# A change to a kernel

A Trainium2 kernel in raw Bass. Each change is traced through the code before it is run; then its result is given, and at the end why.

## The inputs

From the reference program:

~~~python
D_MODEL = 1024
BATCH = 1
SEQ = 256
DEPTH = 1
CHUNK = 64
EPS = 1e-6
N_BRANCH = 2
CONV_DIM = D_MODEL
CONV_WIDTH = 3
SSM_EXPAND = 2
D_SSM = SSM_EXPAND * D_MODEL
SSM_HEAD_DIM = 64
SSM_HEADS = D_SSM // SSM_HEAD_DIM
SSM_GROUPS = 8
SSM_STATE = 128
SSM_CONV_WIDTH = 4
SSM_CONV_DIM = D_SSM + 2 * SSM_GROUPS * SSM_STATE
DT_MIN = 1e-3
DT_MAX = 1e-1
D_FF = 4 * D_MODEL
N_MOD = 6
HEAD_DIM = 64
FOX_HEADS = 8
DIFF_HEADS = 4
FOX_WIDTH = FOX_HEADS * HEAD_DIM
DIFF_WIDTH = DIFF_HEADS * 2 * HEAD_DIM
MIX_WIDTH = FOX_WIDTH + DIFF_WIDTH
IN_WIDTH = 3 * FOX_WIDTH + FOX_HEADS + 3 * DIFF_WIDTH
D_FF_2 = ((8 * D_MODEL // 3 + 255) // 256) * 256
BLOCK_Q = 128
_drawn_inputs = setup_inputs
def setup_inputs(seed=0):
    out = dict(first_inputs(seed))
    for name, value in second_inputs(seed + 1).items():
        if name != "x":
            out[name + "_2"] = value
    return out
def setup_inputs(seed=0):
    import zlib
    import numpy as np
    out = dict(_drawn_inputs(seed))
    spreads = {}
    factors = {'ssm_conv_b': 8.0,
     'd_skip': 7.037,
     'ssm_norm_w': 3.275,
     'ln1_g_2': 8.0,
     'ln2_g_2': 8.0,
     'b_f_2': 8.0,
     'fox_qk_g_2': 8.0,
     'diff_qk_g_2': 8.0,
     'diff_lam_2': 3.197,
     'diff_norm_g_2': 26.428}
    for name, (base, spread) in spreads.items():
        noise = np.random.default_rng([zlib.crc32(name.encode()), seed]).standard_normal(out[name].shape)
        drawn = base * np.exp(spread * noise) if base else spread * noise
        out[name] = __import__('jax').numpy.asarray(drawn.astype(out[name].dtype))
    for name, factor in factors.items():
        out[name] = (out[name] * factor).astype(out[name].dtype)
    return out
~~~

## The kernel

This version passes the check below. Parts that the changes do not touch are left out, as marked.

~~~python
from contextlib import ExitStack
import numpy as np
import concourse.bass as bass
from concourse import mybir
F32 = mybir.dt.float32
F32R = mybir.dt.float32r
I32 = mybir.dt.int32
ALU = mybir.AluOpType
ACT = mybir.ActivationFunctionType
AX_X = mybir.AxisListType.X
P = 128
T = 256
TT = T // P
D = 1024
KB = D // P
CW = 256
NB = CW // P
DSSM = 2 * D
HEADS = 32
GROUPS = 8
HD = 64
DFF1 = 4 * D
DFF2 = 2816
EPS = 1e-6
NEG = -1.0e30
LAM_INIT = 0.2
# ... lines 27 to 32 stand in the diff
class Step:
    def __init__(self, kind, j, part, kts, cols, act, kt0=0, k=0, nk=1):
        self.kind, self.j, self.part, self.kts, self.cols = kind, j, part, kts, cols
        self.act, self.kt0, self.k, self.nk = act, kt0, k, nk
        self.tokens_out = kind in ("fv", "dv")
        self.last = k == nk - 1
        self.g = None
        self.group = 1
        self.banks = None
        self.full = kts * cols == KB * CW
        self.tile = None
def plan():
    steps = []
    def add(kind, j, w, r0, rows, c0, cols, act, kt0=0, k=0, nk=1):
        steps.append(Step(kind, j, (w, r0, rows, c0, cols), rows // P, cols, act, kt0, k, nk))
    w_in = "w_in"
    GL, CB, CC, CX, Z, XBC = 0, 2 * D, 3 * D, 4 * D, 5 * D, 5 * D + DSSM
    for j in range(16):
        add("xbc", j, w_in, 0, D, XBC + (2 * j + 16) % 32 * P, CW, U1)
    for j in range(4):
        add("cc", j, w_in, 0, D, CC + j * CW, CW, U1)
        add("cx", j, w_in, 0, D, CX + j * CW, CW, U1)
        add("cb", j, w_in, 0, D, CB + j * CW, CW, U1)
    def gated_conv(j):
        add("gc", j, w_in, 0, D, GL + j * CW, CW, U1)
        add("co", j, "w_conv_out", 0, D, j * CW, CW, YC)
    for j in range(2):
        gated_conv(j)
    for j in range(8):
        add("z", j, w_in, 0, D, Z + j * CW, CW, U1)
# ... lines 63 to 76 left out
    for kind, j, c0 in (("dq", 0, 1544), ("dk", 0, 2056), ("fg", 0, 1536), ("dq", 1, 1800), ("dk", 1, 2312),
# ... lines 78 to 82 left out
    for j in range(DFF2 // CW):
        add("gt", j, "w_gate_2", 0, D, j * CW, CW, U4)
        add("u2", j, "w_up_2", 0, D, j * CW, CW, U4)
    for j in range(4):
        for k, rows in enumerate((D, D, DFF2 - 2 * D)):
            add("d2", j, "w_down_2", k * D, rows, j * CW, CW, HID2, k * KB, k, 3)
# ... lines 89 to 96 left out
    for n, s in enumerate(steps):
        if s.kind in ("xbc", "up", "dq", "o2", "gt") and s.j == 0:
# ... lines 99 to 103 left out
    for n, s in enumerate(steps):
# ... lines 105 to 108 left out
        for nb in range(NB):
            at = spare.get(n, [])
            if nb < len(at) and at[nb]:
                s.banks.append(at[nb])
            else:
                s.banks.append(f"acc{turn % NACC}")
# ... lines 115 to 117 left out
        if s.group == 2:
            spare[n + 1] = [None, {"dq": "M2", "o2": "M3"}.get(s.kind, "M0")]
        if s.kind == "dq" and s.j == 0:
# ... lines 121 to 137 left out
        at += len(v)
    at = 0
    for name in ("conv_w", "ssm_norm_w", "final_norm", "ln1_g_2", "ln2_g_2", "ssm_conv_b"):
        v = w[name].reshape(-1, P)
        rows[1, at:at + len(v)] = v
        at += len(v)
    for name in ("fox_qk_g_2", "diff_qk_g_2"):
        v = w[name][0]
        rows[1, at:at + 2, 0:HD] = v
        rows[1, at:at + 2, HD:P] = v
        at += 2
    rows[1, at:at + 1] = w["diff_norm_g_2"]
    rows[2] = w["ssm_conv_w"].reshape(P, P)
    cols = rows.transpose(2, 0, 1).reshape(P, 3 * P)
    vec = np.concatenate([w[name].reshape(-1) for name in ("dt_bias", "a_log", "d_skip", "b_f_2", "diff_lam_2")])
    return np.concatenate([cols, np.broadcast_to(vec, (P, N_VEC))], axis=1)
def build(nc, a, out):
    steps = plan()
    NS = len(steps)
    first = {}
    for n, s in enumerate(steps):
        first.setdefault((s.kind, s.j, s.k), n)
    start_of = {}
    for n, s in enumerate(steps):
        start_of.setdefault(s.kind, n)
    QK_ORDER = [(s.kind, s.j) for s in steps if s.kind in ("dq", "dk", "fq", "fk")]
    X0, C0, Z0, I0 = (start_of[k] for k in ("xbc", "cc", "z", "dq"))
    SCAN0 = C0 + 1
    SOFT_AT = X0 + 5
# ... lines 167 to 180 stand in the diff
    PV_AT = {20: (0,), 21: (1,), 22: (2,), 23: (3,), 25: (4, 5), 26: (6, 7), 27: (8, 9), 28: (10, 11)}
    FG = start_of["fg"]
    LO_NB = 1
    last_slots = range(NB * 13, NB * 13 + 3)
    stream = [("ada", 0), ("ada", 1), ("ada", 2), ("ada", 3), ("step", 0), ("ada", 4), ("ada", 5), ("step", 1),
              ("ada", 6), ("ada", 7), ("step", 2), ("step", 3), ("dt", 0)]
    for n in range(4, NS):
        stream.append(("step", n))
        for m in col_at.get(n - 4, ()):
            stream.append(("col", m))
    with ExitStack() as ctx, ExitStack() as programs:
        def sb(name, shape, dt=F32, stack=ctx):
            return stack.enter_context(nc.sbuf_tensor(name, shape, dt))
        sems = {}
        class Sems:
            def __call__(self, name):
                if name not in sems:
                    sems[name] = ctx.enter_context(nc.semaphore(name))
                return sems[name]
        S = Sems()
        raw = sb("raw", [P, NRAW, KB, CW])
        w_hi = sb("w_hi", [P, NHL, KB, CW], F32R)
        w_lo = sb("w_lo", [P, NHL, KB, CW], F32R)
        sb("stagger", [P, STAGGER // 4])
        uh = sb("uh", [P, KB, T], F32R)
        ul = sb("ul", [P, KB, T], F32R)
        arena = ExitStack()
        xs = sb("xs", [P, 16, T], F32, arena)
        bct = sb("bct", [P, 16, T], F32, arena)
        xdt = sb("xdt", [P, TT, DSSM], F32, arena)
# ... lines 211 to 225 left out
        v = sb("v", [P, TT, D], F32, arena)
# ... lines 227 to 254 left out
        tri = sb("tri", [P, T])
        mask_st = sb("mask_st", [P, P])
        mask_r = sb("mask_r", [P, P], F32R)
        ident_r = sb("ident_r", [P, P], F32R)
        pick = sb("pick", [P, HEADS], F32R)
        mask_ts = sb("mask_ts", [P, 3 * P])
        dist_ts = sb("dist_ts", [P, 3 * P])
        eps = sb("eps", [P, 2])
        eps_ones = sb("eps_ones", [P, P])
        fr = sb("fr", [P, NF, T])
        stg = sb("stg", [P, 2, T + 3])
        cv = sb("cv", [P, 2, T])
        cct = sb("cct", [P, 2, T])
        gt = sb("gt", [P, 2, T])
        sq = sb("sq", [P, 4, T])
        rt = sb("rt", [P, 2, T])
        exb = sb("exb", [P, 3 * P])
        arena = ExitStack()
        cum_t = sb("cum_t", [P, 3 * P], F32R, arena)
        arena.close()
        maps = sb("maps", [P, 3 * 2 * 3 * P])
        seg, ex, sc = (maps[:, i * 6 * P:(i + 1) * 6 * P].rearrange("p (a b) -> p a b", b=3 * P) for i in range(3))
        colw = sb("colw", [P, 2, D])
        nmx = sb("nmx", [P, 2, 2])
        qr = rt[:, :, :].rearrange("p a b -> p (a b)")
        qt = sc[:, :, :].rearrange("p a b -> p (a b)")[:, 0:2 * T]
        rs = sb("rs", [P, 4, 2])
        rr = sb("rr", [P, 4, 2])
        EX = [ex[:, 0, :], ex[:, 1, :]] + [t_[:, :, :].rearrange("p a b -> p (a b)")[:, 0:3 * P] for t_ in (gt, cct)]
        EXS = [ex[:, 0, :], ex[:, 1, :], exb[:, :], qr[:, 0:3 * P]]
        dtr = cct[:, :, :].rearrange("p a b -> p (a b)")[:, 0:6 * TT * HEADS]\
            .rearrange("p (a b) -> p a b", b=TT * HEADS)
        dt_sb = sb("dt_sb", [P, TT, HEADS])
        dta = sb("dta", [P, TT, 2 * HEADS])
        nac = sb("nac", [P, TT, HEADS])
        hb = par_all[:, 3 * P:3 * P + 3 * HEADS].rearrange("p (a b) -> p a b", b=HEADS)
        nega = sb("nega", [P, HEADS])
        dsk = sb("dsk", [P, HEADS // 2])
        bf = par_all[:, 3 * P + 3 * HEADS:3 * P + 3 * HEADS + 8]
        lamw = par_all[:, 3 * P + 3 * HEADS + 8:3 * P + N_VEC].rearrange("p (a b) -> p a b", b=HD)
        fcum = sb("fcum", [P, TT, 8])
        acc = [ctx.enter_context(nc.psum_tensor(f"acc{i}", [P, 512], F32)) for i in range(NACC)]
        M0, M1, M2, M3, M4 = (ctx.enter_context(nc.psum_tensor(f"m{i}", [P, 512], F32)) for i in range(5))
        Z_BANK = [(M1, "M1"), (M2, "M2"), (M3, "M3"), (M0, "M0")]
        BANK = {f"acc{i}": b for i, b in enumerate(acc)} | {"M0": M0, "M1": M1, "M2": M2, "M3": M3, "M4": M4}
        PV_BANK = ["M4"] * 4 + ["M4", "M1", "M2", "M0"]
        ln_cols, ada_b = par[:, 0, 0:16], par[:, 0, 16:112]
        conv_w, norm_w, final_w = par[:, 1, 0:24], par[:, 1, 24:40], par[:, 1, 40:48]
        ln2_cols, ssm_b, qk_gain, dn_gain = par[:, 1, 48:64], par[:, 1, 64:96], par[:, 1, 96:100], par[:, 1, 100:101]
        ssm_w = par[:, 2, :]
        SH = [mod[:, 0:8], mod[:, 24:32], None, mod[:, 48:56], mod[:, 72:80]]
        SCL = [mod[:, 8:16], mod[:, 32:40], None, mod[:, 56:64], mod[:, 80:88]]
        GATE = [mod[:, 16:24], mod[:, 40:48], mod[:, 64:72], mod[:, 88:96]]
        LN = [ln_cols[:, 0:8], ln_cols[:, 8:16], None, ln2_cols[:, 0:8], ln2_cols[:, 8:16]]
        NORM_U = [U1, U2, None, U3, U4]
        NEG_LAM = small[:, 0:1]
        def dest(i):
            for base, hi, lo, n0 in ((HID2, hidh, hidl, 0), (U4, uh, ul, 0), (MX, mxh, mxl, None), (U3, uh, ul, 0),
                                     (HID, hidh, hidl, 0), (U2, uh, ul, 0), (MG, ych, ycl, 0), (YS, ysh, ysl, 0),
                                     (YC, ych, ycl, 0), (U1, uh, ul, 0)):
                if i >= base:
                    b = i - base
                    if n0 is None:
                        b = (b + 4) % 8
                    return hi[:, b, :], lo[:, b, :]
# ... lines 320 to 332 left out
        def drained(s, nb):
            i = NB * s.j + nb
            if s.kind in ("dq", "dk", "fq", "fk"):
                return "qk_raw", NB * QK_ORDER.index((s.kind, s.j)) + nb + 1
            return {
# ... lines 338 to 341 left out
                "d2": ("x_ready", 4 * KB + i + 1), "up": ("f_ready", HID + i + 1), "gt": ("silu_g", i + 1),
# ... lines 343 to 365 left out
        def split_late(n):
            return I0 <= n < start_of["o2"]
# ... lines 368 to 370 left out
        for s_ in steps:
            unfinished.append(unfinished[-1] + (not s_.last))
# ... lines 373 to 379 left out
        def _(sp):
# ... lines 381 to 383 left out
            for item in stream:
                kind, n = item
                if kind == "col":
                    if n == C2COL:
# ... lines 388 to 413 left out
        def _(pool):
# ... lines 415 to 429 left out
            for i, o in enumerate((0, HD)):
# ... lines 431 to 453 left out
            for i, o in enumerate((0, HEADS)):
# ... lines 455 to 487 left out
            for n in range(NS):
                s = steps[n]
                for nb in range(NB):
                    if split_late(n):
                        attn_slot(NB * (n - I0) + nb)
                    if s.kind == "cb":
                        lo_part(YC + NB * s.j + nb)
                    q = NB * (n - SCAN0) + nb
                    if 0 <= q < HEADS:
                        pool.wait_ge(S("exp_done"), q + 1)
                        pool.wait_ge(S("sc_done"), q // 4 + 1)
                        pool.tensor_tensor(EXS[q % 4], EXS[q % 4], sc[:, q // 4 % 2, :], ALU.mult).then_inc(S("mul_done"), 1)
                zs = n - Z0
                if 1 <= zs < 9:
                    k = 2 * (zs % 2)
                    pool.wait_ge(S("zsq"), NB * zs)
                    pool.tensor_tensor(sq[:, k, :], sq[:, k, :], sq[:, k + 1, :], ALU.add).then_inc(S("zpair"), 1)
                if 0 <= zs < 8:
                    for nb in range(NB):
                        b = NB * zs + nb
                        pool.wait_ge(S("sz_done"), b + 1)
                        pool.wait_ge(S("yadd_done"), b + 1)
                        pool.tensor_tensor(xs[:, b, :], xs[:, b, :], gt[:, nb, :], ALU.mult).then_inc(S("yz_done"), 1)
                for b in z_blocks(zs):
                    lo_part(YS + b)
                if s.kind == "so" and s.last:
                    for nb in range(NB):
                        lo_part(MG + NB * s.j + nb)
                for kind, norm in (("wo", 1), ("dn", 2), ("o2", 4)):
                    if s.kind == kind and s.last:
                        for nb in range(NB):
                            if 1 <= NB * s.j + nb < KB - 1:
                                add_squares(norm, NB * s.j + nb)
                if s.kind == "up" and s.j == 0:
                    for i in range(U2, HID):
                        lo_part(i)
                if s.kind == "up":
                    for nb in range(NB):
                        lo_part(HID + NB * s.j + nb)
# ... lines 527 to 533 stand in the diff
                if s.kind == "fv" and s.j == 1:
                    for at in last_slots:
                        attn_slot(at)
                if s.kind == "gt" and s.j == 0:
                    for i in range(U4, HID2):
                        lo_part(i)
                if s.kind == "u2":
                    for nb in range(NB):
                        lo_part(HID2 + NB * s.j + nb)
        @block.scalar
        def _(act):
            def split_hi(n):
                s = steps[n]
                wait_raw(act, n)
                if n - NHL >= NAT:
                    wait_step(act, n - NHL)
                act.activation(w_hi[:, n % NHL, 0:s.kts, 0:s.cols], raw_of(n), ACT.Copy)\
                   .then_inc(S("hi_ready"), 1)
            def hi_part(i, shift=None):
                hi, _ = dest(i)
                x = fr[:, i % NF, :]
                act.wait_ge(S("f_ready"), i + 1)
                if shift is None:
                    act.activation(hi, x, ACT.Copy).then_inc(S("act_hi"), 1)
                else:
                    act.activation(hi, x, ACT.Identity, bias=shift)
                    act.activation(x, x, ACT.Identity, bias=shift).then_inc(S("act_hi"), 1)
            def x_square(n, b):
                if n == 0:
                    act.wait_ge(S("x_in"), 16)
# ... lines 564 to 598 left out
            def log1p_exp_parts(w, z, k):
                act.wait_ge(S(("dt_z", "fg_z")[k]), 1)
                link(act.activation(w[:, 0, :], z, ACT.Abs))
                act.activation(w[:, 1, :], w[:, 0, :], ACT.Exp, scale=-1.0).then_inc(S("sp_e"), 1)
                act.wait_ge(S("sp_w"), k + 1)
                act.activation(w[:, 3, :], w[:, 2, :], ACT.Ln).then_inc(S("sp_ln"), 1)
# ... lines 605 to 616 left out
            for b in range(KB):
                if b == KB - 1:
                    split_hi(2)
# ... lines 620 to 667 left out
            for n in range(NS):
                s = steps[n]
                if 3 <= n < NS - 2 and not split_late(n):
                    split_hi(n + 2)
# ... lines 672 to 692 left out
                for nb in range(NB):
                    bank = BANK[s.banks[nb]]
                    ps, free = bank[:, 0:T], S(drained(s, nb)[0])
                    takes = s.last and s.kind in ("xbc", "cc", "gc", "z", "gs", "up", "dq", "dk", "fq", "fk", "fv",
                                                  "dv", "gt")
# ... lines 698 to 712 left out
                    if s.kind in ("gc", "gs"):
# ... lines 714 to 718 left out
                        act.activation(gt[:, nb, :], ps, ACT.Sigmoid).then_inc(free, 1)
                    if s.kind == "z":
# ... lines 721 to 725 left out
                        act.activation(gt[:, nb, :], ps, ACT.Silu).then_inc(free, 1)
                    if s.kind == "up":
# ... lines 728 to 730 left out
                        act.activation(gt[:, nb, :], ps, ACT.Relu).then_inc(S("relu"), 1)
                    if s.kind == "gt":
# ... lines 733 to 735 left out
                        act.activation(gt[:, nb, :], ps, ACT.Silu).then_inc(free, 1)
                    if s.kind in ("dq", "dk", "fq", "fk"):
                        b = {"dq": 0, "dk": 4, "fq": 8, "fk": 12}[s.kind] + NB * s.j + nb
# ... lines 739 to 746 left out
                    if nb == 0 and prev in ("dq", "dk", "fq", "fk"):
# ... lines 748 to 754 left out
                        fb = (i + 16) % 32
                        dst = xs[:, fb, :] if fb < 16 else bct[:, fb - 16, :]
                        act.wait_ge(S("conv_done"), i + 1)
                        act.activation(dst, cv[:, i % 2, :], ACT.Silu).then_inc(S("silu_done"), 1)
                    if takes and pending:
                        hi_part(pending.pop())
                    base = {"cb": YC, "so": MG, "up": HID, "u2": HID2}.get(s.kind)
                    if base is not None and s.last:
                        pending.append(base + NB * s.j + nb)
                    for kind, norm in (("wo", 1), ("dn", 2), ("o2", 4)):
                        if s.kind == kind and s.last:
                            x_square(norm, NB * s.j + nb)
                    q = NB * (n - SCAN0) + nb
                    if 0 <= q < HEADS:
                        if q % 4 == 0:
                            g = q // 4
                            act.wait_ge(S("scores"), g + 1)
                            if g == 0:
                                act.wait_ge(S("pc"), N_CONST)
                            if g >= 2:
                                act.wait_ge(S("mul_done"), 4 * (g - 1))
                            act.activation(sc[:, g % 2, :], M3[:, 0:3 * P], ACT.Copy).then_inc(S("sc_done"), 1)
                        if q == 0:
                            act.wait_ge(S("nac_done"), 1)
                        act.wait_ge(S("bc_done"), q + 1)
                        if q >= 4:
                            act.wait_ge(S("y_done"), q - 3)
                        bank = (M1, M2)[q % 2]
                        act.activation(EXS[q % 4][:, 0:T], bank[:, 0:T], ACT.Exp, bias=nac[:, 0, q:q + 1])
                        act.activation(EXS[q % 4][:, T:T + P], bank[:, T:T + P], ACT.Exp, bias=nac[:, 1, q:q + 1])\
# ... lines 785 to 792 stand in the diff
                        act.wait_ge(S("dt_mm"), 1)
                        act.activation(gt[0:HEADS, 0, :], M0[0:HEADS, 0:T], ACT.Copy).then_inc(S("dt_t"), 1)
# ... lines 795 to 801 stand in the diff
                    if n == SOFT_AT + 2 and nb == 0:
                        act.wait_ge(S("ac_done"), 1)
# ... lines 804 to 810 stand in the diff
                if s.kind == "wo" and s.j == 3:
                    x_norm(1)
                if s.kind == "dn" and s.j == 3 and s.last:
                    x_norm(2)
                if s.kind == "fv" and s.j == 1:
                    for at in last_slots:
                        attn_slot(at)
                if s.kind == "o2" and s.j == 3:
                    x_norm(4)
        @block.tensor
        def _(pe):
            free = {}
            def take(bank):
                if bank in free:
                    pe.wait_ge(S(free[bank][0]), free[bank][1])
            pe.wait_ge(S("pc"), N_FIRST)
            def x_sum(n):
                take("M4")
                if n:
                    take("M3")
                if n == 0:
                    for i in range(KB):
                        pe.wait_ge(S("xsq"), i + 1)
                        pe.matmul(M4[:, 0:T], ones[:, :], sq[:, i % 4, :], start=(i == 0), stop=(i == KB - 1))\
                          .then_inc(S("xsum_done"), 1)
                else:
                    last = sq[:, square_at(n, KB - 1) % 4, :]
                    pe.wait_ge(S("sq_added"), added_at(n, KB - 2) + 1)
                    pe.matmul(M4[:, 0:T], ones[:, :], rt[:, 0, :], start=True, stop=False)
                    if n == 2:
# ... lines 841 to 872 left out
            def product_part(n, nb, i):
# ... lines 874 to 899 left out
                for j, (l, r) in enumerate(pairs):
# ... lines 901 to 965 left out
            def x_transpose(i):
# ... lines 967 to 970 left out
                for t in range(TT):
# ... lines 972 to 974 left out
            def attn_slot(at):
                if at in S_AT:
# ... lines 977 to 982 left out
                    if fox:
                        pe.wait_ge(S("fcum_done"), 2)
                        pe.wait_ge(S("fcum_zero"), 1)
                        for r, bank in enumerate((M1, M2)):
# ... lines 987 to 1006 left out
                if group:
# ... lines 1008 to 1012 left out
                    for t, (o, n_) in enumerate(((0, T), (P, P))):
# ... lines 1014 to 1027 left out
            for n in range(NS):
                s = steps[n]
                for nb in range(NB):
                    products(n, nb)
                    if n == SOFT_AT + 2 and nb == 0:
                        pe.wait_ge(S("dta_done"), 1)
                        take("M3")
                        for t in range(TT):
                            o = M3[:, t * HEADS:(t + 1) * HEADS]
                            if t:
                                pe.matmul(o, ones[:, :], dta[:, 0, 0:HEADS], start=True, stop=False)
                            pe.matmul(o, tri[:, 0:P], dta[:, t, 0:HEADS], start=(t == 0), stop=True)
                        pe.matmul(M3[0:2 * HEADS, T:2 * T], dta[:, 0, :], tri[:, :], start=True, stop=False)
                        pe.matmul(M3[0:2 * HEADS, T + P:2 * T], dta[:, 1, :], tri[:, 0:P], start=False, stop=True)\
                          .then_inc(S("ac_done"), 1)
                        free["M3"] = ("cum_done", 1)
                    zs = n - Z0
                    slot = NB * (n - X0) + nb
                    if 18 <= slot < 34:
                        x_transpose(slot - 18)
                    if 0 <= NB * (n - SCAN0) + nb < HEADS + 2:
                        scan_slot(NB * (n - SCAN0) + nb)
                    if nb == 0 and n and steps[n - 1].kind in ("dq", "dk", "fq", "fk"):
                        take("M0")
                        pe.wait_ge(S("qsq"), NB * (jq + 1))
                        jq += 1
                        pe.matmul(M0[:, :], blk64[:, :], sq[:, 2:4, :].rearrange("p a b -> p (a b)"), start=True, stop=True)\
                          .then_inc(S("qsum_done"), 1)
                        free["M0"] = ("qsum_read", jq)
                    if split_late(n):
                        attn_slot(NB * (n - I0) + nb)
                    if n == 3 and nb == 1:
                        pe.wait_ge(S("dt_lo"), 1)
                        take("M0")
                        for i in range(KB):
                            for j, (w, x) in enumerate(((dt_hi, uh), (dt_hi, ul), (dt_lo, uh))):
                                ins = pe.matmul(M0[0:HEADS, 0:T], w[:, i, :], x[:, i, :], start=(i == 0 and j == 0),
                                                stop=(i == KB - 1 and j == 2))
                        ins.then_inc(S("dt_mm"), 1)
                    if n == 4 and nb == 1:
                        pe.wait_ge(S("dt_t"), 1)
                        for t in range(TT):
                            ins = pe.transpose(M0[:, T + t * HEADS:T + (t + 1) * HEADS], gt[0:HEADS, 0, t * P:(t + 1) * P],
# ... lines 1071 to 1083 stand in the diff
                            o = M4[:, t * 8:(t + 1) * 8]
                            if t:
                                pe.matmul(o, ones[:, :], dta[:, 0, 0:8], start=True, stop=False)
                            pe.matmul(o, tri[:, 0:P], dta[:, t, 0:8], start=(t == 0), stop=True)
                        pe.matmul(M4[0:2 * HEADS, T:2 * T], dta[:, 0, :], tri[:, :], start=True, stop=False)
                        pe.matmul(M4[0:2 * HEADS, T + P:2 * T], dta[:, 1, :], tri[:, 0:P], start=False, stop=True)\
                          .then_inc(S("fc_done"), 1)
                        free["M4"] = ("fcum_done", 2)
                zs = n - Z0
                if 1 <= zs < 9:
                    g = zs - 1
                    bank, name = Z_BANK[g // 2]
                    if g % 2 == 0:
                        take(name)
                    if g in (0, 2):
                        pe.wait_ge(S("exp_done"), HEADS)
                    pe.wait_ge(S("zpair"), zs)
                    pe.matmul(bank[:, g % 2 * T:(g % 2 + 1) * T], ones[:, :], sq[:, 2 * (zs % 2), :], start=True, stop=True)\
                      .then_inc(S("zsum_done"), 1)
                    free[name] = ("f_ready", YS + 4 * (g // 2 + 1))
                if s.kind == "wo" and s.j == 3:
                    x_sum(1)
                    keep_busy(7)
                if s.kind == "dn" and s.j == 3 and s.last:
                    x_sum(2)
                    keep_busy(7)
                if s.kind == "fv" and s.j == 1:
                    for at in last_slots:
                        attn_slot(at)
                if s.kind == "o2" and s.j == 3:
# ... lines 1114 to 1116 left out
        def _(dve):
# ... lines 1118 to 1149 left out
            def softplus(w, z, k, sign):
                dve.wait_ge(S("sp_e"), k + 1)
                link(dve.tensor_scalar(w[:, 2, :], w[:, 1, :], 1.0, None, ALU.add))
                dve.tensor_scalar(w[:, 4, :], w[:, 2, :], -1.0, None, ALU.add).then_inc(S("sp_w"), 1)
                dve.wait_ge(S("sp_w"), k + 1)
                link(dve.tensor_tensor(w[:, 4, :], w[:, 1, :], w[:, 4, :], ALU.subtract))
                link(dve.reciprocal(w[:, 0, :], w[:, 2, :]))
                link(dve.tensor_tensor(w[:, 4, :], w[:, 4, :], w[:, 0, :], ALU.mult))
                dve.wait_ge(S("sp_ln"), k + 1)
                link(dve.tensor_tensor(w[:, 4, :], w[:, 4, :], w[:, 3, :], ALU.add))
                link(dve.tensor_scalar(w[:, 0, :], z, sign, 0.0, ALU.mult, ALU.max))
                link(dve.tensor_tensor(w[:, 4, :], w[:, 4, :], w[:, 0, :], ALU.add))
# ... lines 1162 to 1234 left out
                            slope = 2.0 ** (-8.0 * (m // 2 + 1) / 4)
                            link_l(dve.scalar_tensor_tensor(L, dist_ts[:, :], slope, bank[:, 0:3 * P], ALU.mult, ALU.add), m)
                        else:
                            f = m - 8
                            dve.scalar_tensor_tensor(L[:, 0:P], bank[:, 0:P], fcum[:, 0, f:f + 1], mask_ts[:, 0:P],
                                                     ALU.add, ALU.add)
                            link_l(dve.scalar_tensor_tensor(L[:, P:3 * P], bank[:, P:3 * P], fcum[:, 1, f:f + 1],
                                                            mask_ts[:, P:3 * P], ALU.add, ALU.add), m)
                        dve.tensor_reduce(nmx[:, b, 0:1], L[:, 0:P], AX_X, ALU.max, negate=True)
                        dve.tensor_reduce(nmx[:, b, 1:2], L[:, P:3 * P], AX_X, ALU.max, negate=True)\
                           .then_inc(S("mx_done"), 1)
            def link_l(ins, m):
                ins.then_inc(S("l_done"), 1)
                dve.wait_ge(S("l_done"), m + 1)
            jq = 0
            for n in range(NS):
                s = steps[n]
                if n + 2 < NS and not split_late(n) and s.kind != "xbc":
                    split_lo(n + 2)
                if n == MOD1_AT:
                    dve.wait_ge(S("col_sum"), 40 - NB * NA0)
                    make_gain(1)
                if n == MOD2_AT:
                    dve.wait_ge(S("col_sum"), 48 - NB * NA0)
                if s.kind == "o2" and s.j == 0:
                    dve.wait_ge(S("col_sum"), 72 - NB * NA0)
                if s.kind == "d2" and s.j == 0 and s.k == 0:
                    dve.wait_ge(S("col_sum"), NCOL)
                for nb in range(NB):
# ... lines 1264 to 1270 stand in the diff
                                          bf.unsqueeze(1).to_broadcast([P, TT, 8]), ALU.add).then_inc(S("fg_z"), 1)
                    if s.kind == "xbc":
                        i = NB * s.j + nb
                        fb = (i + 16) % 32
                        dve.wait_ge(S("cv_init"), i + 1)
                        for tap in (2, 1, 0):
                            o = 3 - tap
                            ins = dve.scalar_tensor_tensor(cv[:, i % 2, o:T], ps[:, 0:T - o],
                                                           ssm_w[:, 32 * tap + fb:32 * tap + fb + 1], cv[:, i % 2, o:T],
                                                           ALU.mult, ALU.add)
                            if tap:
                                link(ins)
                        ins.then_inc(free, 1)
                        if nb == 0 and n == 2:
                            dve.wait_ge(S("dt_hi"), 1)
                            dve.tensor_tensor(dt_lo[:, :, :], dt_raw[:, :, :], dt_hi[:, :, :].bitcast(F32), ALU.subtract)\
                               .then_inc(S("dt_lo"), 1)
                        elif nb == 0:
                            split_lo(n + 3 if n < 2 else n + 2)
                        if nb == 0 and n == 5:
                            dve.wait_ge(S("dt_tr"), 1)
                            dve.tensor_tensor(dtr[:, 0, :].rearrange("p (t h) -> p t h", h=HEADS),
                                              M0[:, T:T + TT * HEADS].rearrange("p (t h) -> p t h", h=HEADS),
                                              hb[:, 0, :].unsqueeze(1).to_broadcast([P, TT, HEADS]), ALU.add)\
                               .then_inc(S("dt_z"), 1)
                    slot = NB * (n - X0) + nb
                    if 18 <= slot < 34:
                        i = slot - 18
                        dve.wait_ge(S("xs_t"), i + 1)
                        dve.tensor_tensor(xdt[:, :, i * P:(i + 1) * P].rearrange("p t (h d) -> p t h d", d=HD),
                                          (M3, M4)[i % 2][:, 0:T].rearrange("p (t h d) -> p t h d", t=TT, d=HD),
                                          dt_sb[:, :, 2 * i:2 * i + 2].unsqueeze(3).to_broadcast([P, TT, 2, HD]),
# ... lines 1303 to 1322 left out
                    if s.kind == "co":
                        ready()
                        dve.wait_ge(S("gate"), NB * s.j + nb + 1)
                        dve.tensor_tensor(mc[:, NB * s.j + nb, :], ps, gt[:, nb, :], ALU.mult).then_inc(S("gate_used"), 1)
                    if s.kind == "so" and s.last:
                        ready()
                        dve.wait_ge(S("gate"), 8 + NB * s.j + nb + 1)
                        dve.tensor_tensor(cv[:, nb, :], ps, gt[:, nb, :], ALU.mult).then_inc(S("gate_used"), 1)
# ... lines 1331 to 1334 left out
                    for kind, gate in (("wo", 0), ("dn", 1), ("o2", 2), ("d2", 3)):
                        if s.kind == kind and s.last:
                            ready()
                            b = NB * s.j + nb
                            dve.scalar_tensor_tensor(xT[:, b, :], ps, GATE[gate][:, b:b + 1], xT[:, b, :], ALU.mult,
                                                     ALU.add).then_inc(S("x_ready"), 1)
                    if s.kind == "up":
                        i = HID + NB * s.j + nb
                        dve.wait_ge(S("relu"), NB * s.j + nb + 1)
                        dve.tensor_tensor(f_slot(i), ps, gt[:, nb, :], ALU.mult).then_inc(S("f_ready"), 1)
                    if s.kind == "u2":
                        i = HID2 + NB * s.j + nb
                        ready()
                        dve.wait_ge(S("silu_g"), NB * s.j + nb + 1)
                        dve.tensor_tensor(f_slot(i), ps, gt[:, nb, :], ALU.mult).then_inc(S("f_ready"), 1)
                    q = NB * (n - SCAN0) + nb
                    if 0 <= q < HEADS + 2:
                        yadd_slot(q)
                    prev = steps[n - 1] if n else None
                    if nb == 1 and prev and prev.kind in ("dq", "dk", "fq", "fk"):
                        jq += 1
                        dve.wait_ge(S("qroot"), jq)
                        ins = dve.scalar_tensor_tensor(qt, M0[:, :], HD * EPS, qr, ALU.add, ALU.mult)
                        ins.then_inc(S("qsum_read"), 1)
                        dve.wait_ge(S("qsum_read"), jq)
                        link(dve.scalar_tensor_tensor(qt, qt, -0.5 / HD, qr, ALU.mult, ALU.mult))
                        link(dve.scalar_tensor_tensor(qr, qt, 1.5, qr, ALU.add, ALU.mult))
                        base, gcol = {"dq": (0, small[:, 7:8]), "dk": (4, qk_gain[:, 3:4]), "fq": (8, small[:, 6:7]),
                                      "fk": (12, qk_gain[:, 1:2])}[prev.kind]
                        for half in range(NB):
                            b = base + NB * prev.j + half
                            dve.scalar_tensor_tensor(qk[:, b, :], qk[:, b, :], gcol, rt[:, half, :], ALU.mult, ALU.mult)\
# ... lines 1367 to 1373 stand in the diff
                        low = fcum_t[HEADS:2 * HEADS, P:3 * P]
                        link(dve.tensor_tensor(low, M4[HEADS:2 * HEADS, T:2 * T], low.bitcast(F32), ALU.subtract))
                        dve.tensor_copy(fcum_t[0:2 * HEADS, 0:P], fcum_t[0:2 * HEADS, P:2 * P].bitcast(F32))\
                           .then_inc(S("fcum_done"), 1)
                    if split_late(n) and nb == LO_NB:
                        split_lo(n + 2)
                    if n == SOFT_AT + 2 and nb == 0:
                        dve.wait_ge(S("cum_hi"), 1)
                        dve.tensor_scalar(nac[:, :, :].rearrange("p a b -> p (a b)"), M3[:, 0:TT * HEADS], -1.0, None,
                                          ALU.mult).then_inc(S("nac_done"), 1)
                        low = cum_t[HEADS:2 * HEADS, 0:T]
                        link(dve.tensor_tensor(low, M3[HEADS:2 * HEADS, T:2 * T], low.bitcast(F32), ALU.subtract))
                        dve.tensor_copy(cum_t[0:2 * HEADS, T:3 * P], cum_t[0:2 * HEADS, P:T].bitcast(F32)).then_inc(S("cum_done"), 1)
                if n == SOFT_AT:
                    softplus(dtr[:, 1:6, :], dtr[:, 0, :], 0, 1.0)
                    flat = lambda t_: t_[:, :, :].rearrange("p a b -> p (a b)")
                    link(dve.tensor_copy(flat(dt_sb), dtr[:, 5, :]))
                    for t in range(TT):
                        ins = dve.tensor_tensor(dta[:, t, :].rearrange("p (a h) -> p a h", h=HEADS),
# ... lines 1393 to 1399 stand in the diff
                        ins = dve.tensor_copy(dta[:, :, o:o + 8], dtr[:, 5, 0:16].rearrange("p (t h) -> p t h", h=8))
                    ins.then_inc(S("nlf_done"), 1)
                zs = n - Z0
                for b in z_blocks(zs):
                    g = b // NB
                    dve.wait_ge(S("zroot"), g // 2 + 1)
                    dve.scalar_tensor_tensor(f_slot(YS + b), xs[:, b, :], norm_w[:, b:b + 1],
                                             Z_BANK[g // 2][0][:, g % 2 * T:(g % 2 + 1) * T], ALU.mult,
                                             ALU.mult).then_inc(S("f_ready"), 1)
                for m in col_at.get(n - 1, ()):
                    c = NB * NA0 + m
                    if c == 48:
                        dve.wait_ge(S("cact"), 2)
                    dve.wait_ge(S(f"col_in{m % 2}"), 16 * (m // 2 + 1))
                    w = colw[:, m % 2, :]
                    dve.tensor_tensor_reduce(w, w, cact[:, :], 1.0, ada_b[:, c:c + 1], ALU.mult, ALU.add,
                                             mod[:, c:c + 1]).then_inc(S("col_sum"), 1)
                if s.kind == "wo" and s.j == 3:
                    x_norm(1)
                if s.kind == "dn" and s.j == 3 and s.last:
                    dve.wait_ge(S("col_sum"), 64 - NB * NA0)
                    make_gain(3)
                    link(dve.tensor_tensor(gain[:, 3, :], gain[:, 3, :], final_w, ALU.mult))
                    x_norm(2)
                    final_norm()
                if s.kind == "fv" and s.j == 1:
                    for at in last_slots:
                        attn_slot(at)
                if s.kind == "o2" and s.j == 3:
                    dve.wait_ge(S("col_sum"), 88 - NB * NA0)
                    make_gain(4)
                    x_norm(4)
def kernel(**inputs):
# ... lines 1433 to 1461 left out
~~~

## The check

Each version is built for the chip and then run in the instruction-level simulator with its race detector on. The run must end, and the outputs must be finite and agree with the reference within bounds. A version can fail by a data race, a semaphore race, a deadlock, NaN or inf, wrong values, a read of memory that it has not written, or a refusal by the build. The simulator fills memory that was never written with NaN and refuses most reads of bytes that still belong to an earlier tile.

## Change 1, to the kernel above

~~~diff
--- before.py
+++ after.py
@@ -27,6 +27,7 @@
 NRAW, NHL, NACC, NF = 3, 3, 3, 4
 STAGGER = 448
 C2_GAP = 4
+DOUBLE = (1, 4, 6, 9, 11, 14)
 NA0 = 2 * D // CW
 NAT = 2
 U1, YC, YS, MG, U2, HID, U3, MX, U4, HID2 = 0, 8, 16, 32, 40, 48, 80, 88, 96, 104
@@ -167,14 +168,19 @@
     NCOL = 12 * KB - NB * NA0
     C2COL = 48 - NB * NA0
     U0, W0 = start_of["up"], start_of["dn"]
-    COL0 = SCAN0 + 14
-    col_step = [COL0 + m + (C2_GAP if m >= C2COL else 0) for m in range(NCOL)]
-    col_at = {n: [m] for m, n in enumerate(col_step)}
+    G0, D0 = start_of["gt"], start_of["d2"]
+    col_step = [SCAN0 + 4 + m for m in range(C2COL)] + list(range(SCAN0 + 4 + C2COL + C2_GAP, W0 - 1))
+    for k in range(I0 - W0):
+        col_step += [W0 - 1 + k] * (2 if k in DOUBLE else 1)
+    col_step += [G0 + 3 + k for k in range(NCOL - len(col_step))]
+    col_at = {}
+    for m, n in enumerate(col_step):
+        col_at.setdefault(n, []).append(m)
     C2_AT = col_step[C2COL]
     def col_ready(c):
         return col_step[c - NB * NA0 - 1] + 2
     MOD1_AT = col_ready(40)
-    assert MOD1_AT <= U0 and col_ready(64) <= start_of["dq"] and col_ready(88) <= start_of["gt"]
+    assert MOD1_AT <= U0 and col_ready(64) <= start_of["dq"] and col_ready(88) <= start_of["gt"] and col_step[-1] + 2 < D0
     MOD2_AT = W0
     S_AT = {6: 0, 8: 1, 12: 2, 14: 3, 16: 4, 18: 5, 20: 6, 22: 7}
     T_AT = {9: 0, 11: 1, 15: 2, 17: 3, 19: 4, 20: 5, 21: 6, 22: 7, 23: 8, 24: 9, 25: 10, 26: 11}
@@ -527,7 +533,7 @@
                 if s.kind == "dq" and s.j == 0:
                     for i in range(U3, MX):
                         lo_part(i)
-                if n == FG + 1:
+                if n == FG + 2:
                     pool.wait_ge(S("nlf_done"), 1)
                     pool.tensor_copy(fcum_t[2 * HEADS:P, :], ident[2 * HEADS:P, 0:1].to_broadcast([P - 2 * HEADS, 3 * P]))\
                         .then_inc(S("fcum_zero"), 1)
@@ -785,8 +791,10 @@
                            .then_inc(S("exp_done"), 1)
                     if split_late(n):
                         attn_slot(NB * (n - I0) + nb)
-                    if split_late(n) and nb == 0:
+                    if n == I0 and nb == 0:
                         split_hi(n + 2)
+                    if split_late(n) and split_late(n + 1) and nb == 1:
+                        split_hi(n + 3)
                     if n < 2 and nb == 0:
                         split_hi(n + 3)
                     if n == 4 and nb == 0:
@@ -795,7 +803,7 @@
                     if n == FG + 1 and nb == 0:
                         act.wait_ge(S("acc_ready"), steps[FG].g + NB)
                         act.activation(cv[0:8, 0, :], BANK[steps[FG].banks[0]][0:8, 0:T], ACT.Copy).then_inc(S("fg_t"), 1)
-                    if n == FG + 2 and nb == 1:
+                    if n == FG + 3 and nb == 1:
                         act.wait_ge(S("fc_done"), 1)
                         act.activation(fcum_t[0:2 * HEADS, P:3 * P], M4[0:2 * HEADS, T:2 * T], ACT.Copy)\
                            .then_inc(S("fcum_hi"), 1)
@@ -804,7 +812,7 @@
                         act.activation(cum_t[0:2 * HEADS, 0:T], M3[0:2 * HEADS, T:2 * T], ACT.Copy).then_inc(S("cum_hi"), 1)
                 if n == SOFT_AT:
                     log1p_exp_parts(dtr[:, 1:6, :], dtr[:, 0, :], 0)
-                if n == FG + 1:
+                if n == FG + 2:
                     log1p_exp_parts(dtr[:, 1:6, 0:16], dtr[:, 0, 0:16], 1)
                 for b in z_blocks(zs):
                     hi_part(YS + b)
@@ -1071,13 +1079,13 @@
                                                ident[0:HEADS, 0:HEADS])
                         ins.then_inc(S("dt_tr"), 1)
                         free["M0"] = ("dt_z", 1)
-                    if n == FG + 1 and nb == 1:
+                    if n == FG + 2 and nb == 0:
                         pe.wait_ge(S("fg_t"), 1)
                         for t in range(TT):
                             ins = pe.transpose(BANK[steps[FG].banks[0]][:, T + t * 8:T + (t + 1) * 8],
                                                cv[0:8, 0, t * P:(t + 1) * P], ident[0:8, 0:8])
                         ins.then_inc(S("fg_tr"), 1)
-                    if n == FG + 2 and nb == 1:
+                    if n == FG + 3 and nb == 1:
                         pe.wait_ge(S("nlf_done"), 1)
                         take("M4")
                         for t in range(TT):
@@ -1264,7 +1272,7 @@
                     bank = BANK[s.banks[nb]]
                     ps, free = bank[:, 0:T], S(drained(s, nb)[0])
                     ready = lambda: dve.wait_ge(S("acc_ready"), s.g + nb + 1)
-                    if n == FG + 1 and nb == 1:
+                    if n == FG + 2 and nb == 0:
                         dve.wait_ge(S("fg_tr"), 1)
                         dve.tensor_tensor(dtr[:, 0, 0:16].rearrange("p (t h) -> p t h", h=8),
                                           BANK[steps[FG].banks[0]][:, T:T + 16].rearrange("p (t h) -> p t h", h=8),
@@ -1367,7 +1375,7 @@
                                .then_inc(S("qk_done"), 1)
                     if split_late(n):
                         attn_slot(NB * (n - I0) + nb)
-                    if n == FG + 2 and nb == 1:
+                    if n == FG + 3 and nb == 1:
                         dve.wait_ge(S("fcum_hi"), 1)
                         dve.tensor_scalar(fcum[:, :, :].rearrange("p a b -> p (a b)"), M4[:, 0:16], -1.0, None, ALU.mult)\
                            .then_inc(S("fcum_done"), 1)
@@ -1393,7 +1401,7 @@
                                                 dt_sb[:, t, :].unsqueeze(1).to_broadcast([P, 2, HEADS]),
                                                 nega[:, :].unsqueeze(1).to_broadcast([P, 2, HEADS]), ALU.mult)
                     ins.then_inc(S("dta_done"), 1)
-                if n == FG + 1:
+                if n == FG + 2:
                     softplus(dtr[:, 1:6, 0:16], dtr[:, 0, 0:16], 1, -1.0)
                     link(dve.memset(dta[:, :, :], 0.0))
                     for o in (0, HEADS):
~~~

### Trace

1. The diff in order.
- `DOUBLE` is added: a tuple of step offsets.
- The column schedule (`col_step`, `col_at`, the assert) is rebuilt. It touches `colw`, `col_in0/1`, `col_sum`, `C2_AT`, and through `col_ready` also `MOD1_AT`.
- Pool's `fcum_zero` block moves from FG+1 to FG+2 (`fcum_t` rows 64 up).
- ACT's late `split_hi(n + 2)` at nb 0 becomes `split_hi(n + 3)` at nb 1, with a start at I0 (`raw`, `w_hi`, `hi_ready`).
- ACT's `fcum_hi` copy moves from FG+2 to FG+3 (M4, `fcum_t`), and its `log1p_exp_parts` from FG+1 to FG+2 (`dtr`, which lies in `cct`).
- PE's transposes move from FG+1 nb 1 to FG+2 nb 0 (FG's bank, `cv`, `fg_tr`), and its cumulative matmuls from FG+2 to FG+3 nb 1 (M4, `fc_done`).
- DVE's `fg_z` moves to FG+2 nb 0, the `fcum_done` block to FG+3 nb 1, and softplus to the end of FG+2.

2. Does the column list have exactly NCOL entries? NA0 = 8, so NCOL = 96 - 16 = 80 and C2COL = 32. The printed lines give xbc 0..15, C0 = 16, SCAN0 = 17. The steps between z and dq are partly left out. The probable count from shapes is U0 = 60, W0 = 76, I0 = 92.
- The first part is 21..52, 32 entries.
- The second is range(57, 75), 18 entries, total 50.
- The third is 75..90 with six doubled, 22 entries, total 72.
- The last is G0+3..G0+10, 8 entries, total 80.

The last part is sized by `NCOL - len(col_step)`, so the total is 80 whenever the earlier parts do not exceed it.

3. Are the waits on `col_sum` met by earlier work on DVE itself? DVE sums `col_at.get(n - 1)` at the end of step n.
- Column 40 is index 23, step 44, so MOD1_AT = 46 and the sum was made at the end of 45.
- Column 48 is index 31, step 52, summed at 53, ahead of 76.
- Column 64 is index 47, step 72, ahead of the last dn.
- The wait before o2 needs index 55, a step near 79.
- Column 88 is index 71, step 90, summed at 91, ahead of `make_gain(4)`.
- The wait at d2 needs all 80; the last sum is at G0+11 and D0 is G0+22.

The assert agrees, so no DVE self-wait hangs.

4. Can two columns in one step jam the two-slot `colw`? Take step C = 76 (k = 1) with indices m and m+1. The stream puts both loads after step 80's weights. Reusing the slot of m+1 needs the sum of m-1, from step 75, made at the end of DVE step 76. The load of m needs an older sum. DVE consumes both at the end of step 77. The doubled offsets 1, 4, 6, 9, 11, 14 are never adjacent, so the preceding step always holds one column. Weights of step 81 queue behind these loads but are first split by DVE at step 79 or ACT at 79, after the sum at 76. No cycle arises. Each parity has its own semaphore, and the next load of a parity follows the sum of the last. The exact SP waits are in lines left out; any wait on the sum that frees the slot is satisfiable.

5. Is the new vector `c_2` put in place too early? `C2_AT` becomes 57. The preceding column is step 52, summed at 53, a distance of five steps. The old spacing was the same: COL0+31 to COL0+36. DVE waits `S("cact"), 2` when c == 48. `colw` is allocated outside the printed arena closings. The reload of `cact` is in lines left out.

6. Does every step still get one hi split, in order? Step I0-1 gives I0+1. Step I0 gives I0+2 at nb 0 and I0+3 at nb 1. Each later late step n gives n+3, up to n = o2-2, giving o2+1. Step o2-1 fails `split_late(n + 1)`. Step o2 gives o2+2 by the ordinary line. The sequence has no gap and no repeat.

7. Split n+3 reuses slot n % 3, which step n itself reads. `split_hi` does `wait_step(act, n)` first. PE's products for (n, 1) need the hi and lo parts of step n, which are made earlier: lo(n) comes from DVE in step n-2. They also need a free bank; drains of older slots on ACT precede this point. The attention work of slot 2(n-I0)+1 on ACT precedes the split too. Step n's raw slot was freed by both splits of step n before SP loads n+3. DVE's `split_lo(n + 2)` needs hi(n+2), now issued one step earlier. The order is sound.

8. Follow the forget chain. FG = I0+2.
- ACT writes `cv[0:8, 0, :]` at FG+1 nb 0 and raises `fg_t`.
- PE transposes at FG+2 nb 0 and raises `fg_tr`.
- DVE waits for it at the head of FG+2 nb 0 and raises `fg_z`.
- ACT's log part and DVE's softplus come at the end of FG+2 and raise `nlf_done`.
- Pool waits for that at the end of FG+2, PE at FG+3 nb 1.
- ACT copies at FG+3 nb 1 and DVE finishes there.

All five parts moved together.

9. DVE's early position deserves a check: it blocks at the start of FG+2 nb 0 while PE first runs products, the M0 sum and `attn_slot(8)`. The M0 take needs `qsum_read` from DVE at nb 1 of FG. `qsq` comes from the squares of step FG+1. Slot 8 is S_AT map 1; its q and k blocks come from dq 0 and dk 0, finished on DVE at I0+1 and FG. Nothing printed there needs DVE at FG+2. At FG+3 nb 1, ACT's split for FG+6 waits for step FG+3's products, which PE issues before `fc_done`.

10. Does FG's own bank get reused before the transposes? PE now runs `products(FG+2, 0)` first. If that bank were `steps[FG].banks[0]`, a take waiting for `fg_z` would hang. With three rotating banks this is a serious possibility. The spare-bank lines for dq 0 and the turn update are left out, so it cannot be closed or confirmed. Placing the transposes at slot 8, just ahead of `T_AT` slot 9, fits an FG bank outside the rotation, but that is only a hint.

11. Is `cct` still needed as scratch? `dtr` covers all 384 floats that `EX[3]` uses. Map 3's scores are at slot 14, step I0+7. Softplus ends at step I0+4, and ACT's exponential for map 3 needs DVE's `l_done`, after softplus in program order with its links. `gt` for map 2 is not part of `dtr`. The first fox map is m = 8, well past slot 11, and PE waits `fcum_done` 2 and `fcum_zero`. The take of M4 precedes the matmuls, and PV uses M4 only from slot 20.

12. Weighing: the column schedule, split order, scratch and semaphore chain all close on printed lines. The riskiest new access is the transpose into FG's bank after `products(FG+2, 0)`; `pe.wait_ge(S("fg_t"), 1)` orders its input and `fg_tr` its reader, while bank assignment stays unseen. If it fails, a hang there would come first. The forecast is a pass.

Verdict before the run: it passes the check (chance of passing: 70 in 100).

### Result

The version failed with a data race.

~~~text
RaceCondition: Single-core race (core 0)
READ(cct) without proper synchronization with prior op WRITE(cct) which is Activation instruction #514, but this READ is only synchronized with Activation instructions through #513.
Prior Instruction I-2334 : ACT Activation wait:S[mx_done]>=4 out=[dt.float32@cct_set:[[512, 128], [1, 128]], dt.float32@rs_set+6:[[8, 128], [1, 1]]] in=[dt.float32@maps_set+384:[[2304, 128], [1, 128]], dt.float32@nmx_set+2:[[4, 128], [1, 1]], 1, 0] func=ActivationFunctionType.Exp 
Current Instruction I-2348 : ACT Activation wait:S[fg_z]>=1 out=[dt.float32@cct_set+64:[[512, 128], [1, 16]]] in=[dt.float32@cct_set:[[512, 128], [1, 16]], 0, 1, 0] func=ActivationFunctionType.Abs  update:S[act_chain]++1
~~~

## Trying a fix

The prior instruction is ACT's Exp for the fourth map: it waits mx_done>=4 and writes cct, which is EX[3]. The current one, waiting fg_z>=1, is the Abs reading dtr[:, 0, 0:16], also cct. Step 11 counted S_AT entries as single maps, but each likely fills M1 and M2: 8 entries, 16 maps, fox from m = 8. Entry 1 at slot 8 is maps 2 and 3. FG + 2 is I0+4, slots 8 and 9, so fg_z is written before the Exp and read after it. Moving the logarithm, softplus and their feeders from FG + 1 caused this. One repair is to finish with dtr before slot 8. All four producers return to FG + 1, before slot 8. Pool's fill and the FG + 3 tail do not touch dtr and stay.

~~~diff
--- before.py
+++ after.py
@@ -813,5 +813,5 @@
                 if n == SOFT_AT:
                     log1p_exp_parts(dtr[:, 1:6, :], dtr[:, 0, :], 0)
-                if n == FG + 2:
+                if n == FG + 1:
                     log1p_exp_parts(dtr[:, 1:6, 0:16], dtr[:, 0, 0:16], 1)
                 for b in z_blocks(zs):
@@ -1080,5 +1080,5 @@
                         ins.then_inc(S("dt_tr"), 1)
                         free["M0"] = ("dt_z", 1)
-                    if n == FG + 2 and nb == 0:
+                    if n == FG + 1 and nb == 1:
                         pe.wait_ge(S("fg_t"), 1)
                         for t in range(TT):
@@ -1273,5 +1273,5 @@
                     ps, free = bank[:, 0:T], S(drained(s, nb)[0])
                     ready = lambda: dve.wait_ge(S("acc_ready"), s.g + nb + 1)
-                    if n == FG + 2 and nb == 0:
+                    if n == FG + 1 and nb == 1:
                         dve.wait_ge(S("fg_tr"), 1)
                         dve.tensor_tensor(dtr[:, 0, 0:16].rearrange("p (t h) -> p t h", h=8),
@@ -1402,5 +1402,5 @@
                                                 nega[:, :].unsqueeze(1).to_broadcast([P, 2, HEADS]), ALU.mult)
                     ins.then_inc(S("dta_done"), 1)
-                if n == FG + 2:
+                if n == FG + 1:
                     softplus(dtr[:, 1:6, 0:16], dtr[:, 0, 0:16], 1, -1.0)
                     link(dve.memset(dta[:, :, :], 0.0))
~~~

DVE now finishes softplus and its copies out of dtr before its slot 8 work, whose mx_done ACT needs for the Exp into cct, so that overwrite is ordered after the last read. The early split of FG + 4 waits for step FG + 1's products, which PE issues before the transposes. The remaining risk is the tail at FG + 3: M4 or fcum_t may meet attention work at slot 11 in left-out lines. That is moderate, and a pass is likelier. Chance of passing: 77 in 100.

The patched version passed the check.

The run confirms that the forget scratch is safe once it is used up before slot 8, and that the tail at `FG + 3` and Pool's fill at `FG + 2` hold with it; the patched version was not run on a chip. The patch cures the fault. It gives up the later place of the transposes, `fg_z`, logarithm and softplus, and keeps the column schedule and the hi-split order. That slot 8 carries maps 2 and 3 rests on left-out lines; `mx_done>=4` on the write to `cct`, ahead of the `Abs` on ACT, and the pass agree with it.

## Why change 1 failed

The deciding rule is that a view does not own its buffer: a value in shared scratch must be read for the last time before a write through another view reaches the same bytes, and a read after a write on ACT needs synchronization too, as the message states.

Before the change, DVE ended softplus and its copies to `dta` after slot 7. It raised `mx_done` for the second pair in program order after that, and ACT's exponential waits for that count. The same semaphore therefore kept the write into `EX[3]` behind the last use of `dtr`.

A mere wait between the two ACT instructions would not repair the moved version: z would still be lost. A chip would likely compute wrong values (not run).

The trace in hindsight. Step 11 failed: "Map 3's scores are at slot 14, step I0+7." It read the `S_AT` values as single maps; step 9 did the same with "Slot 8 is S_AT map 1".

The claim that map 3's exponential follows DVE's softplus is therefore false: on DVE `attn_slot(8)` stands in the nb loop, softplus after it. Step 11 rightly saw that `cct` is shared, but closed on the wrong slot. Step 12 carries the same error when it says that the scratch closes on printed lines.

Step 10's suspected hang over FG's bank did not occur: the failing run got past the transposes, since its `Abs` had `fg_z`. The patched version takes the transposes back to `FG + 1`, so its pass says nothing more of that placement.

To carry over. When a step's work moves later and its scratch is a view of a shared buffer, list every other view of that buffer and recount which maps each slot carries before placing their writes against the new window.
